# A change to a kernel

A Trainium2 kernel in raw Bass for eight cores. Each change is traced through the code before it is run; then its result is given, and at the end why.

## The inputs

From the reference program:

~~~python
D_MODEL = 1024
BATCH = 8
SEQ = 2048
DEPTH = 2
DEC_BATCH = 128
DEC_SEQ = 8
PAST_LEN = 16384
PAGE_SIZE = 128
LRU_WIDTH = 3 * D_MODEL // 2
LRU_BLOCKS = 8
LRU_BLOCK = LRU_WIDTH // LRU_BLOCKS
LRU_CONV = 4
LRU_C = 8.0
GLA_HEADS = 4
GLA_DK = D_MODEL // (2 * GLA_HEADS)
GLA_DV = D_MODEL // GLA_HEADS
GLA_RANK = 16
GLA_TAU = 16.0
GLA_CHUNK = 64
D_FF = ((8 * D_MODEL // 3 + 127) // 128) * 128
FFN_CONV = 3
NORM_EPS = 1e-6
IN_SIZES = (LRU_WIDTH, LRU_WIDTH, GLA_HEADS * GLA_DK, GLA_HEADS * GLA_DK, GLA_HEADS * GLA_DV,
            GLA_HEADS * GLA_DV, GLA_RANK, D_MODEL, D_MODEL)
N_IN = sum(IN_SIZES)
kernel_name = "hybrid_rglru_gla_convffn_adaln_step"
def setup_inputs(seed: int = 0) -> dict:
    key = jax.random.key(seed)
    ks = iter(jax.random.split(key, 40))
    f32 = jnp.float32
    def nrm(shape, scale=1.0):
        return jax.random.normal(next(ks), shape, f32) * scale
    D = D_MODEL
    a0 = jax.random.uniform(next(ks), (DEPTH, LRU_WIDTH), f32, 0.9, 0.999)
    s = a0 ** (1.0 / LRU_C)
    lam = jnp.log(s) - jnp.log1p(-s)
    return {
        'x_prompt': nrm((BATCH, SEQ, D)),
        'x_sample': nrm((DEC_BATCH, DEC_SEQ, D)),
        'c_prompt': nrm((BATCH, D)),
        'c_sample': nrm((DEC_BATCH, D)),
        'state_lru_h': nrm((DEPTH, DEC_BATCH, LRU_WIDTH)),
        'state_lru_conv': nrm((DEPTH, DEC_BATCH, LRU_CONV - 1, LRU_WIDTH)),
        'state_gla': nrm((DEPTH, DEC_BATCH, GLA_HEADS, GLA_DK, GLA_DV)),
        'state_ffn_conv': nrm((DEPTH, DEC_BATCH, FFN_CONV - 1, D_FF)),
        'ada_w': nrm((DEPTH, D, 6 * D), 0.3 * D ** -0.5),
        'ada_b': nrm((DEPTH, 6 * D), 0.01),
        'norm_mix_g': 1.0 + nrm((DEPTH, D), 0.02),
        'norm_ffn_g': 1.0 + nrm((DEPTH, D), 0.02),
        'w_in': nrm((DEPTH, D, N_IN), D ** -0.5),
        'lru_conv_w': nrm((DEPTH, LRU_CONV, LRU_WIDTH), LRU_CONV ** -0.5),
        'lru_conv_b': nrm((DEPTH, LRU_WIDTH), 0.01),
        'lru_wa': nrm((DEPTH, LRU_BLOCKS, LRU_BLOCK, LRU_BLOCK), LRU_BLOCK ** -0.5),
        'lru_ba': nrm((DEPTH, LRU_WIDTH), 0.01),
        'lru_wx': nrm((DEPTH, LRU_BLOCKS, LRU_BLOCK, LRU_BLOCK), LRU_BLOCK ** -0.5),
        'lru_bx': nrm((DEPTH, LRU_WIDTH), 0.01),
        'lru_lambda': lam,
        'gla_w_lr': nrm((DEPTH, GLA_RANK, GLA_HEADS * GLA_DK), GLA_RANK ** -0.5),
        'gla_b_lr': nrm((DEPTH, GLA_HEADS * GLA_DK), 0.01),
        'gla_norm_g': 1.0 + nrm((DEPTH, GLA_DV), 0.02),
        'w_branch_a': nrm((DEPTH, LRU_WIDTH, D), LRU_WIDTH ** -0.5),
        'w_branch_b': nrm((DEPTH, GLA_HEADS * GLA_DV, D), (GLA_HEADS * GLA_DV) ** -0.5),
        'w_out': nrm((DEPTH, D, D), D ** -0.5),
        'ffn_w_up': nrm((DEPTH, D, 2 * D_FF), D ** -0.5),
        'ffn_conv_w': nrm((DEPTH, FFN_CONV, D_FF), FFN_CONV ** -0.5),
        'ffn_conv_b': nrm((DEPTH, D_FF), 0.01),
        'ffn_w_down': nrm((DEPTH, D_FF, D), D_FF ** -0.5),
        'final_norm_g': 1.0 + nrm((D,), 0.02),
    }
~~~

## The kernel

This version passes the check below. Parts that the changes do not touch are left out, as marked.

~~~python
import numpy as np
from contextlib import ExitStack
import concourse.bass as bass
import concourse.mybir as mybir
from concourse.bass_utils import run_bass_kernel_spmd
F32 = mybir.dt.float32
BF16 = mybir.dt.bfloat16
AF = mybir.ActivationFunctionType
ALU = mybir.AluOpType
MUL, ADD = ALU.mult, ALU.add
NCORES = 8
D = 1024
# ... lines 13 to 18 left out
V_ADAB, V_GMIX, V_GFFN, V_LCW, V_LCB, V_LBA, V_LBX, V_LLAM, V_BLR, V_FCW, V_FCB, V_GFIN, NV = \
    0, 48, 56, 64, 112, 124, 136, 148, 160, 164, 230, 252, 260
GROUPS = [(0, 6, False), (6, 6, False), (12, 4, True)]
# ... lines 22 to 24 left out
BLOCKS = [[(0, 384, 384, 0), (384, 384, 384, 0)],
          [(0, 384, 384, 0), (384, 384, 384, 0)],
          [(0, 256, 256, 0), (256, 384, 256, 128)]]
GN = [768, 768, 640]
# ... lines 29 to 31 left out
    for g3 in range(4):
# ... lines 33 to 41 left out
class Sig:
# ... lines 43 to 47 left out
    def up(self, *key):
        assert key not in self.now, key
        self.n += self.step
        self.now[key] = self.n
        return self.sem, self.step
    def mark(self, *key):
        self.now[key] = self.n
    def at(self, *key):
        if self.book.final:
            return self.sem, self.known[key]
        return self.sem, self.step
class Ring:
    def __init__(self, tiles):
        self.tiles, self.i, self.free, self.place, self.was = tiles, 0, [None] * len(tiles), {}, {}
# ... lines 62 to 67 left out
        self.was[key] = self.free[i]
        self.free[i] = (sig, done)
    def of(self, *key):
        return self.tiles[self.place[key]]
    def before(self, *key):
        was = self.was[key]
        return was and was[0].at(*was[1])
class Banks:
# ... lines 76 to 78 left out
    def take(self, name, key, sig, *done):
        nums = self.RANGES[name]
        i = self.i.get(name, 0)
        self.i[name] = i + 1
        return self.take_bank(nums[i % len(nums)], key, sig, *done)
    def take_bank(self, i, key, sig, *done):
        was, self.free[i] = self.free[i], (sig, done)
        self.place[key] = i
        return self.tiles[i], was and was[0].at(*was[1])
    def of(self, *key):
        return self.tiles[self.place[key]]
# ... lines 90 to 96 left out
def v3(ap2, t):
    return ap2.rearrange("p (j t) -> p j t", t=t)
# ... lines 99 to 106 left out
def program(book):
# ... lines 108 to 140 left out
    with ExitStack() as ctx:
        def sb(name, shape, dt=F32):
            return ctx.enter_context(nc.sbuf_tensor(name, list(shape), dt))
# ... lines 144 to 150 left out
        U = sb("U", (128, 28 * NMAX), BF16)
        yAT = [U[:, 0:12 * n].rearrange("p (c n) -> p c n", n=n) for n in GN]
# ... lines 153 to 179 left out
        vec = [sb("vecs%d" % l, (128, NV)) for l in range(2)]
# ... lines 181 to 203 left out
        wlr = sb("wlr", (16, 512), BF16)
        lhs_t = smpT[:, 0:192].rearrange("p (c s) -> p c s", s=16)
        lcs_t = smpT[:, 192:768].rearrange("p (c s j) -> p c s j", s=16, j=3)
        ONF = ONB[:, :].bitcast(F32)
        fcs_t = ONF[:, 0:704].rearrange("p (c s j) -> p c s j", s=16, j=2)
# ... lines 209 to 215 stand in the diff
        epsc = sb("epsc", (128, 1))
        banks = Banks([ctx.enter_context(nc.psum_tensor("ps%d" % i, [128, 512], F32))[:, :] for i in range(8)])
        konst = sig("konst")
        in_vec, in_c, in_lri, in_wlr = sig("in_vec", 16), sig("in_c", 16), sig("in_lri", 16), sig("in_wlr", 16)
        in_x = [sig("in_x%d" % k, 16) for k in range(8)]
# ... lines 221 to 232 left out
        gla_pe, gla_act, gla_dve, gla_pool = sig("gla_pe"), sig("gla_act"), sig("gla_dve"), sig("gla_pool")
        lru_pe, lru_act, lru_dve, lru_pool = sig("lru_pe"), sig("lru_act"), sig("lru_dve"), sig("lru_pool")
# ... lines 235 to 237 left out
        def smp(g):
            return GROUPS[g][2]
        def ntile(g):
            return GROUPS[g][1] + (1 if smp(g) else 0)
        def unit(u):
            return u // 2, u % 2
# ... lines 244 to 247 left out
        def og_items(g, u):
            if smp(g):
                return [(4 * (u - 2) + cc, b) for cc in range(4) for b in range(2)] if u in (2, 3) else []
            return [(4 * (u % 2) + cc, u // 2 - 1) for cc in range(4)] if 1 < u < 6 else []
# ... lines 252 to 257 left out
        def tiles_at(g, u):
            return TA[g].get(u, [])
        def next_tile(g, u):
            return TA[g].get(u + 1, [])
# ... lines 262 to 278 left out
        kess, atms, ons, kms, qdms = Ring(kes_t), Ring(atm_t), Ring(on_t), Ring(km_t), Ring(qdm_t)
        s0fs = Ring([(s0f_t[i], s0_in[i], s0_out[i]) for i in range(4)])
        s0bs = Ring(s0b_t)
        Ts, Ms, Is, Gs, XCs = Ring(l_t[0:4]), Ring(l_t[4:8]), Ring(l_t[8:12]), Ring(l_t[12:16] + l_t[22:23]), Ring(l_t[16:22])
        xps = Ring([l_t[23][:, 0:192], l_t[23][:, 192:384]])
# ... lines 284 to 409 left out
        def proj(e, out, wv, col0, src, c0, w, kc=8):
# ... lines 411 to 502 left out
        def pe_mods(e, l, hs, name):
            if hs[0] == 0 and l == 0:
                e.wait_ge(*set_act.at("sc"))
            ps, was = banks.take(name, ("mods", l, hs[0]), mod_dve, l, hs[-1])
# ... lines 507 to 590 left out
        def dve_t(e, l, g, which, b, k):
            At = (A1, A2)[which][l]
            c0, w, pw, sw = BLOCKS[g][b]
# ... lines 594 to 602 left out
            if k == 7:
# ... lines 604 to 606 left out
                for k2 in range(8):
# ... lines 608 to 617 left out
                    e.tensor_tensor(out=v3(hT[:, k2, 3 + c0 + pw:3 + c0 + w], 8), in0=t3, in1=bc3(modT[l][:, 24 * which + k2, 1:17], 8),
                                    op=ADD).then_inc(*nrm_dve.up(l, g, which, "hs", k2))
        def act_h(e, l, g, which, b, k):
            c0, w, pw, sw = BLOCKS[g][b]
# ... lines 622 to 633 left out
        def dve_y(e, g, b, k):
# ... lines 635 to 639 left out
            e.scalar_tensor_tensor(out=xs, in0=xs, scalar=vec[1][:, V_GFIN + k:V_GFIN + k + 1], in1=rs[:, :w],
                                   op0=MUL, op1=MUL).then_inc(*nrm_dve.up(1, g, 2, "y", b, k))
# ... lines 642 to 656 left out
        def pe_lr(e, l, g, b):
# ... lines 658 to 661 left out
            ps, was = banks.take("H", ("lr", l, g, b), gla_act, l, g, "lr", b)
# ... lines 663 to 666 left out
        def pe_lg(e, l, g, b, h):
            c0, w = BLOCKS[g][b][0:2]
            ps, was = banks.take("GH"[1 - b], ("lg", l, g, b, h), gla_act, l, g, "e1", b, h)
# ... lines 670 to 675 left out
        def pe_qk(e, l, g, b, h):
            c0, w = BLOCKS[g][b][0:2]
            for name, freed in (("q", "qd"), ("k", "kd")):
# ... lines 679 to 681 left out
                ps, was = banks.take("GH"[1 - b], (name, l, g, b, h), gla_dve, l, g, freed, b, h)
                wait_if(e, was)
                proj(e, ps, slab_k(t, 8, 512), h * 128, hT, 3 + c0, w).then_inc(*gla_pe.up(l, g, name, b, h))
# ... lines 685 to 722 left out
        def dve_cum(e, l, g, b, h):
# ... lines 724 to 728 left out
            e.tensor_tensor_scan(out=gfs.of("cum", l, g, b, h)[:, :w], data0=Rp[:, :w], data1=gfs.of("e1", l, g, b, h)[:, :w], initial=0.0,
                                 op0=MUL, op1=ADD).then_inc(*gla_dve.up(l, g, "cum", b, h))
        def dve_qk(e, l, g, b, h):
            c0, w, pw, sw = BLOCKS[g][b]
            E1, E2 = gfs.of("E1", l, g, b, h), gfs.of("E2", l, g, b, h)
            e.wait_ge(*gla_act.at(l, g, "E2", b, h))
            e.tensor_copy(out=Dt[:, h, c0 // 128:(c0 + pw) // 128], in_=v3(E1[:, :pw], 128)[:, :, 127]).then_inc(*gla_dve.up(l, g, "Dt", b, h))
            if sw:
                e.tensor_copy(out=Ds[:, h, :], in_=v3(E1[:, pw:w], 8)[:, :, 7]).then_inc(*gla_dve.up(l, g, "Ds", h))
            e.wait_ge(*gla_pe.at(l, g, "q", b, h))
            e.scalar_tensor_tensor(out=QD[g][h][:, c0:c0 + w], in0=banks.of("q", l, g, b, h)[:, :w], scalar=float(DK) ** -0.5, in1=E1[:, :w],
                                   op0=MUL, op1=MUL).then_inc(*gla_dve.up(l, g, "qd", b, h))
            K = banks.of("k", l, g, b, h)
# ... lines 742 to 745 left out
            else:
# ... lines 747 to 749 left out
                e.tensor_tensor(out=e3, in0=e3, in1=bc3(Ds[:, h, :], 8), op=MUL).then_inc(*gla_dve.up(l, g, "E3", h))
                e.wait_ge(*gla_dve.at(l, g, "E3", h))
                e.tensor_tensor(out=kee[:, 128 * h:128 * h + 128], in0=K[:, pw:w], in1=E2[:, pw:w], op=MUL).then_inc(*gla_dve.up(l, g, "kd", b, h))
# ... lines 753 to 760 left out
        def pe_v(e, l, g, s, t):
# ... lines 762 to 765 left out
            ps, was = banks.take("HG"[s], ("v", l, g, s, t), gla_act, l, g, "v", s, t)
            wait_if(e, was)
            for k in range(8):
                mm = e.matmul(ps, lhsT=hT[:, k, 3 + t * 128:3 + (t + 1) * 128], rhs=wv[:, k, :], start=k == 0, stop=k == 7)
# ... lines 770 to 773 left out
        def pe_og(e, l, g, items):
            for (c, b) in items:
# ... lines 776 to 779 left out
                ps, was = banks.take("G", ("og", l, g, c, b), gla_act, l, g, "og", c, b)
                wait_if(e, was)
                proj(e, ps, slab_k(t_, 8, 512), c % 4 * 128, hT, 3 + c0, w).then_inc(*gla_pe.up(l, g, "og", c, b))
# ... lines 783 to 788 left out
        def pe_ta(e, l, g, t):
            cs = slice(t * 128, (t + 1) * 128)
            s_tile = t == GROUPS[g][1]
            AT, was = banks.take("G", ("at", l, g, t), gla_dve, l, g, "atm", t)
            wait_if(e, was)
            KT, was = banks.take("G", ("kt", l, g, t), gla_act, l, g, "kes", t)
            wait_if(e, was)
            for h in range(4):
                src = kee[:, 128 * h:128 * h + 128] if s_tile else KD[g][h][:, cs]
# ... lines 798 to 800 left out
            for h in range(4):
                mm = e.matmul(AT[:, 128 * h:128 * h + 128], lhsT=KD[g][h][:, cs], rhs=QD[g][h][:, cs], start=True, stop=True)
            mm.then_inc(*gla_pe.up(l, g, "at", t))
        def act_kes(e, l, g, t):
            wait_if(e, kess.before(l, g, t))
            e.wait_ge(*gla_pe.at(l, g, "kt", t))
            e.copy(out=kess.of(l, g, t), in_=banks.of("kt", l, g, t)[:, 0:256].bitcast(BF16)).then_inc(*gla_act.up(l, g, "kes", t))
        def dve_atm(e, l, g, t):
            wait_if(e, atms.before(l, g, t))
            e.wait_ge(*gla_pe.at(l, g, "at", t))
# ... lines 811 to 827 stand in the diff
                    O, was = banks.take("G", ("o", l, g, t, h // 2), gla_dve, l, g, "on", t, h + 1)
                    wait_if(e, was)
                osl = O[:, (h % 2) * 256:(h % 2) * 256 + 256]
                e.matmul(osl, lhsT=atm[:, 128 * h:128 * h + 128], rhs=vTM[g][:, t, h * 256:(h + 1) * 256], start=True, stop=False)
                if t > 0:
                    e.wait_ge(*gla_pool.at(l, g, "Sb", t - 1, h))
# ... lines 834 to 842 stand in the diff
                    e.wait_ge(*gla_pool.at(l, g, "Sb", t - 1, h))
                elif g > 0:
# ... lines 845 to 851 stand in the diff
        def pool_Sb(e, l, g, t):
            for h in range(4):
                e.wait_ge(*gla_pe.at(l, g, "o", t, h))
                e.wait_ge(*gla_dve.at(l, g, "S", t, h))
                e.tensor_scalar(out=Sbf[l][:, h, :], in0=S32[l][:, h, :], scalar1=Dt[:, h, t:t + 1], scalar2=None, op0=MUL).then_inc(*gla_pool.up(l, g, "Sb", t, h))
        def act_osq(e, l, g, t):
            po = 12 * (t % 2)
            s_tile = t == GROUPS[g][1]
            if t >= 2:
                e.wait_ge(*gla_dve.at(l, g, "on", t - 2, 3))
# ... lines 862 to 880 left out
        def dve_on(e, l, g, t):
            po = 12 * (t % 2)
            on = ons.of(l, g, t)
            wait_if(e, ons.before(l, g, t))
            e.wait_ge(*gla_act.at(l, g, "ors", t))
            for h in range(4):
                if t == GROUPS[g][1]:
                    O = os_t[h]
                else:
                    O = banks.of("o", l, g, t, h // 2)[:, (h % 2) * 256:(h % 2) * 256 + 256]
                e.scalar_tensor_tensor(out=on[:, h * 256:(h + 1) * 256], in0=O, scalar=ssq[:, po + 8 + h:po + 9 + h], in1=gn[l][:], op0=MUL, op1=MUL).then_inc(*gla_dve.up(l, g, "on", t, h))
        def pe_tn(e, l, g, t):
            on = ons.of(l, g, t)
            done = ("yt", l, g, t), gla_dve, l, g, "yB", t
            yps, was = banks.take("G", *done)
            wait_if(e, was)
            ypv = yps.bitcast(BF16).rearrange("p (c t) -> p c t", t=128)
            e.wait_ge(*gla_dve.at(l, g, "on", t, 3))
# ... lines 899 to 901 left out
        def dve_yB(e, l, g, t):
# ... lines 903 to 906 left out
            e.tensor_tensor(out=yb, in0=ypv, in1=yb, op=MUL).then_inc(*gla_dve.up(l, g, "yB", t))
# ... lines 908 to 922 left out
        def pool_sample(e, l, g, h, steps):
            t = GROUPS[g][1]
            kes = kess.of(l, g, t)
            if h == 0 and 0 in steps:
                e.wait_ge(*gla_act.at(l, g, "kes", t))
            if 0 in steps:
                wait_if(e, kms.before(l, h))
                e.tensor_tensor(out=v3(kms.of(l, h), 128), in0=bcm(kes[:, 128 * h:128 * h + 128], 4), in1=bc3(M4[:], 128),
                                op=MUL).then_inc(*gla_pool.up(l, g, "km", h))
# ... lines 932 to 936 left out
        def pe_sample(e, l, g, h, steps):
            t = GROUPS[g][1]
            atm, km, qdm = atms.of(l, g, t), v3(kms.of(l, h), 128), qdms.of(l, h)
            if 0 in steps:
                if h == 0:
                    e.wait_ge(*gla_dve.at(l, g, "atm", t))
# ... lines 943 to 949 left out
            for q in steps:
# ... lines 951 to 956 left out
                KV, was = banks.take("L", ("kvS", l, h, q), gla_dve, l, g, "Ss", h, q)
# ... lines 958 to 973 left out
        def dve_sample(e, l, g, h, steps):
            for q in steps:
                sf, land, _ = s0fs.of(l, h, q)
                KV = banks.of("kvS", l, h, q)
# ... lines 978 to 984 left out
        def pe_xl(e, l, g, u):
            g3, b = unit(u)
# ... lines 987 to 990 left out
            for ci in range(3):
                ps, was = banks.take("X", ("xl", l, g, u, ci), lru_dve, l, g, "conv", u, ci)
                wait_if(e, was)
                proj(e, ps, tiled_view(t, 0, ci, 8), 0, hT, c0, w + 3).then_inc(*lru_pe.up(l, g, "xl", u, ci))
        def pe_gates(e, l, g, u):
            g3, b = unit(u)
            w = BLOCKS[g][b][1]
            ta, _ = slab("xl%d" % g3, l, g)
            tx, _ = slab("gl%d" % g3, l, g)
            wa = ta[:, 3072:3968].rearrange("p (k n) -> p k n", n=128)
            wx = tx[:, 3072:3968].rearrange("p (k n) -> p k n", n=128)
            e.wait_ge(*lru_pool.at(l, g, "xcb", u, 2))
            for ci in range(3):
                c = 3 * g3 + ci
                prs = [(pi - 7 * g3, k - 3 * g3) for pi, (k, m) in enumerate(LRU_PAIRS) if m == c]
                for name, wv, freed in (("r", wa, "tr"), ("i", wx, "ti")):
                    ps, was = banks.take("L", (name, l, g, u, ci), lru_act, l, g, freed, u, ci)
                    wait_if(e, was)
                    for ii, (pi, k) in enumerate(prs):
                        mm = e.matmul(ps[:, :w], lhsT=wv[:, pi, :], rhs=xbs.of("xcb", l, g, u, k)[:, :w], start=ii == 0, stop=ii == len(prs) - 1)
                    mm.then_inc(*lru_pe.up(l, g, name, u, ci))
        def pe_gl(e, l, g, u, chunks):
            g3, b = unit(u)
            c0, w = BLOCKS[g][b][0:2]
            t, landed_ = slab("gl%d" % g3, l, g)
            if b == 0 and 0 in chunks:
                e.wait_ge(*landed_)
            for ci in chunks:
                ps, was = banks.take("L", ("gl", l, g, u, ci), lru_act, l, g, "ge", u, ci)
                wait_if(e, was)
                proj(e, ps, tiled_view(t, 0, ci, 8), 0, hT, 3 + c0, w).then_inc(*lru_pe.up(l, g, "gl", u, ci))
        def act_xs(e, l, g, u):
            g3, b = unit(u)
            c0, w, pw, sw = BLOCKS[g][b]
            if not sw:
                return
            for ci in range(3):
                c = 3 * g3 + ci
                xp3 = xps.of(l, g, u, ci)[:, 0:176].rearrange("p (j t) -> p j t", t=11)
                wait_if(e, xps.before(l, g, u, ci))
                if u == 1 and ci == 0:
                    e.wait_ge(*in_lc.at("lc", l))
                e.copy(out=xp3[:, :, 0:3], in_=lcs_t[:, c, :, :]).then_inc(*lru_act.up(l, g, "halo", u, ci))
                e.wait_ge(*lru_pe.at(l, g, "xl", u, ci))
# ... lines 1035 to 1068 stand in the diff
                wait_if(e, xbs.before("xcb", l, g, u, ci))
                e.wait_ge(*lru_dve.at(l, g, "tap", u, ci, 2))
                e.tensor_copy(out=xbs.of("xcb", l, g, u, ci)[:, :w], in_=XCs.of(l, g, u, ci)[:, :w]).then_inc(*lru_pool.up(l, g, "xcb", u, ci))
        def act_gelu(e, l, g, u, chunks):
            w = BLOCKS[g][u % 2][1]
            if u == 0 and 0 in chunks:
# ... lines 1075 to 1078 left out
            for ci in chunks:
                wait_if(e, Gs.before(l, g, u, ci))
                e.wait_ge(*lru_pe.at(l, g, "gl", u, ci))
                e.activation(out=Gs.of(l, g, u, ci)[:, :w], in_=banks.of("gl", l, g, u, ci)[:, :w],
                             func=AF.Gelu_apprx_tanh).then_inc(*lru_act.up(l, g, "ge", u, ci))
        def act_tanh(e, l, g, u):
            g3, b = unit(u)
            w = BLOCKS[g][b][1]
            dr = der[l]
            for ci in range(3):
                c = 3 * g3 + ci
                for name, done, ring, col in (("r", "tr", Ts, 28), ("i", "ti", Is, 40)):
# ... lines 1091 to 1094 left out
        def act_exps(e, l, g, u, after=None):
            g3, b = unit(u)
# ... lines 1097 to 1099 left out
            for ci in range(3):
                c = 3 * g3 + ci
                T, M = Ts.of(l, g, u, ci), Ms.of(l, g, u, ci)
                wait_if(e, Ms.before(l, g, u, ci))
                e.activation(out=M[:, :w], in_=T[:, :w], func=AF.Exp, scale=dr[:, 12 + c:13 + c], bias=dr[:, 12 + c:13 + c]).then_inc(*lru_act.up(l, g, "em", u, ci))
                e.wait_ge(*lru_act.at(l, g, "em", u, ci))
                e.activation(out=T[:, :w], in_=T[:, :w], func=AF.Exp, scale=dr[:, c:c + 1], bias=dr[:, c:c + 1]).then_inc(*lru_act.up(l, g, "ea", u, ci))
                if after:
                    after(ci)
        def act_sqrt(e, l, g, u):
            w = BLOCKS[g][u % 2][1]
# ... lines 1111 to 1155 stand in the diff
                pe_ss(e, *prev, 1, 7, 4)
            pe_lr(e, l, g, 0)
            pe_xl(e, l, g, 0)
            pe_heads(e, l, g, 0)
            pe_lr(e, l, g, 1)
            pe_xl(e, l, g, 1)
            for u in range(8):
                pe_gl(e, l, g, u, range(1 if og_items(g, u - 1)[3:] and not smp(g) else 0, 3))
# ... lines 1164 to 1170 stand in the diff
                if 0 < u < 7:
                    pe_xl(e, l, g, u + 1)
                for t in next_tile(g, u):
                    pe_ta(e, l, g, t)
                if u == 0:
# ... lines 1176 to 1178 left out
                elif u == 1:
                    for t in range(ntile(g)):
                        pe_v(e, l, g, 1, t)
                pe_og(e, l, g, og_items(g, u)[:3])
                if mods_br(l, g, u):
# ... lines 1184 to 1189 stand in the diff
                if smp(g) and u == 3:
                    pe_ta(e, l, g, GROUPS[g][1])
                for h in heads_s(g, u):
                    pe_sample(e, l, g, h, range(4))
        def act_branches(e, l, g):
# ... lines 1195 to 1208 left out
            for u in range(8):
                if heads_s(g, u - 1):
# ... lines 1211 to 1213 left out
                    for t in tiles_at(g, u):
                        act_osq(e, l, g, t)
                else:
                    act_gelu(e, l, g, u, [0, 1])
                    for t in tiles_at(g, u):
                        act_osq(e, l, g, t)
                    act_gelu(e, l, g, u, [2])
                act_tanh(e, l, g, u)
                for t in tiles_at(g, u):
                    act_ors(e, l, g, t)
# ... lines 1224 to 1231 stand in the diff
                    act_heads(e, l, g, 1)
                elif u == 1:
# ... lines 1234 to 1239 stand in the diff
                act_og(e, l, g, og_items(g, u))
                for m in GATES[g].get(u, []):
                    act_G(e, l, g, m)
                if smp(g) and u == 3:
                    act_kes(e, l, g, GROUPS[g][1])
            if smp(g):
                act_osq(e, l, g, GROUPS[g][1])
                act_ors(e, l, g, GROUPS[g][1])
        def dve_branches(e, l, g):
            if l == 1:
                for k in range(8):
                    dve_t(e, 1, g, 0, 1, k)
            elif g > 0:
                for k in range(8):
# ... lines 1254 to 1282 stand in the diff
                    dve_atm(e, l, g, GROUPS[g][1])
                for h in heads_s(g, u):
                    dve_sample(e, l, g, h, range(4))
            if smp(g):
                dve_on(e, l, g, GROUPS[g][1])
            for t in TN[g][8]:
                dve_yB(e, l, g, t)
        def pool_branches(e, l, g):
            def put(name):
                src, n = {"v": (dwqv, 4096), "og": (dwqv, 4096), "xl": (dwxl, 3968), "gl": (dwgl, 3968), "ab": (dwab, 2560)}[name[:-1]]
# ... lines 1293 to 1306 left out
            for u in range(1, 8):
                for h in heads_s(g, u - 1):
                    pool_sample(e, l, g, h, range(4, 8))
                for t in tiles_at(g, u):
# ... lines 1311 to 1346 left out
        def sp_branches_out(e, l, g):
            if smp(g):
                e.wait_ge(*lru_dve.at(l, g, "lho", 7, 2))
                e.wait_ge(*lru_act.at(l, g, "lc", 7, 2))
                e.dma_start(out=olhs[l], in_=lhs_t).then_inc(*out_lc.up("h", l))
                e.dma_start(out=olcs[l], in_=lcs_t).then_inc(*out_lc.up("c", l))
                e.wait_ge(*lru_dve.at(l, g, "yA", 7, 2))
# ... lines 1354 to 1358 left out
        def pe_G(e, l, g, m, name="all"):
# ... lines 1360 to 1366 left out
            for b in range(2):
                c0, w = BLOCKS[g][b][0:2]
                for i, x in enumerate("AB"):
                    ps, was = banks.take(name, ("g" + x, l, g, m, b), mrg_act, l, g, x, m, b)
                    wait_if(e, was)
                    proj(e, ps, tiled_view(t, off + 1024 * i, 0, 8), 0, hT, 3 + c0, w).then_inc(*mrg_pe.up(l, g, "g" + x, m, b))
# ... lines 1373 to 1380 left out
        def pe_merge(e, l, g):
# ... lines 1382 to 1385 left out
            for (m, b) in merge_order():
# ... lines 1387 to 1393 left out
                for k in range(12):
                    if m == 0 and k in (0, 9):
                        e.wait_ge(*lru_dve.at(l, g, "yA", (4 if k == 0 else 6) + b, 2))
# ... lines 1397 to 1405 left out
        def act_merge(e, l, g):
            if smp(g):
                for q in range(4, 8):
                    e.wait_ge(*s0fs.of(l, 3, q)[2].at(l, 3, q))
                e.wait_ge(*gla_dve.at(l, g, "on", GROUPS[g][1], 3))
            for m in range(0 if smp(g) else 2, 8):
                act_G(e, l, g, m)
        def dve_merge(e, l, g):
            for (m, b) in merge_order():
                c0, w = BLOCKS[g][b][0:2]
                for x in "AB":
# ... lines 1417 to 1419 left out
                    e.scalar_tensor_tensor(out=gt[:, :w], in0=gt[:, :w], scalar=1.0, in1=banks.of(x, l, g, m, b)[:, :w],
                                           op0=ADD, op1=MUL).then_inc(*mrg_dve.up(l, g, x, m, b))
                e.wait_ge(*mrg_dve.at(l, g, "B", m, b))
                e.tensor_tensor(out=mrgT[g][:, m, c0:c0 + w], in0=gfs.of("gA", l, g, m, b)[:, :w], in1=gfs.of("gB", l, g, m, b)[:, :w],
                                op=ADD).then_inc(*mrg_dve.up(l, g, "add", m, b))
        def pool_merge(e, l, g):
            e.wait_ge(*gla_pe.at(l, g, "oS", 3, 7) if smp(g) else gla_pe.at(l, g, "o", GROUPS[g][1] - 1, 3))
# ... lines 1427 to 1439 left out
        def dve_resid(e, l, g, name, mo, b, gate_off):
            c0, w, pw, sw = BLOCKS[g][b]
            ps = banks.of(name, l, g, mo, b)
# ... lines 1443 to 1447 left out
            if sw:
# ... lines 1449 to 1452 left out
                e.tensor_tensor(out=v3(tmp, 8), in0=v3(ps[:, pw:w], 8), in1=bc3(modT[l][:, gate_off + mo, 1:17], 8), op=MUL).then_inc(*prj_dve.up(l, g, name, "s", mo))
# ... lines 1454 to 1456 left out
        def pe_out(e, l, g):
# ... lines 1458 to 1460 left out
            for b in range(2):
                c0, w = BLOCKS[g][b][0:2]
                for mo in range(8):
                    ps, was = banks.take("out", ("out", l, g, mo, b), prj_dve, l, g, "out", mo, b)
# ... lines 1465 to 1540 left out
        def act_up(e, l, g):
            items = up_items()
            for i in range(len(items) + 1):
                if i < len(items):
                    f, b = items[i]
                    c0, w, pw, sw = BLOCKS[g][b]
                    ps = banks.of("ug", l, g, f, b)
# ... lines 1548 to 1552 left out
                    if sw:
                        xp3 = xps.of("fx", l, g, f)[:, 0:160].rearrange("p (j t) -> p j t", t=10)
# ... lines 1555 to 1567 left out
        def dve_up(e, l, g):
            items = up_items()
            cw = vec[l][:, V_FCW:V_FCW + 66]
            for i in range(len(items) + 2):
                if i < len(items):
                    f, b = items[i]
                    c0, w, pw, sw = BLOCKS[g][b]
                    ps = banks.of("ug", l, g, f, b)
                    cv = gfs.of("cv", l, g, f, b)
                    e.wait_ge(*ffn_act.at(l, g, "xs", f) if sw else ffn_act.at(l, g, "tap", f, b))
                    for j in (1, 0):
                        wj = cw[:, j * 22 + f:j * 22 + f + 1]
# ... lines 1580 to 1582 left out
                        if sw:
                            op.then_inc(*ffn_dve.up(l, g, "tapp", j, f))
                            xp3 = xps.of("fx", l, g, f)[:, 0:160].rearrange("p (j t) -> p j t", t=10)
# ... lines 1586 to 1614 left out
        def pe_dn(e, l, g):
            nn = next_norm(l, g)
            after = dn_sums()
            for (mo, b) in dn_order():
# ... lines 1619 to 1622 left out
                ps, was = banks.take("dn", ("dn", l, g, mo, b), prj_dve, l, g, "dn", mo, b)
# ... lines 1624 to 1835 left out
def kernel(x_prompt, x_sample, c_prompt, c_sample, state_lru_h, state_lru_conv, state_gla, state_ffn_conv,
# ... lines 1837 to 1843 left out
    vec = np.zeros((2, 128, NV), f32)
# ... lines 1845 to 1868 left out
    def retile(wm):
        wm = np.asarray(wm, f32)
        L, K, M = wm.shape
# ... lines 1872 to 1883 left out
    up = retile(ffn_w_up).reshape(2, 22, 2, 128, 1024).transpose(0, 1, 3, 2, 4)
# ... lines 1885 to 1908 left out
        for g, (t0, nt, smp) in enumerate(GROUPS):
# ... lines 1910 to 1936 left out
        for g, (t0, nt, smp) in enumerate(GROUPS):
# ... lines 1938 to 1950 left out
~~~

## The check

Each version is built for the chip and then run in the instruction-level simulator with its race detector on. The run must end, and the outputs must be finite and agree with the reference within bounds. A version can fail by a data race, a semaphore race, a deadlock, NaN or inf, wrong values, a read of memory that it has not written, or a refusal by the build. The simulator fills memory that was never written with NaN and refuses most reads of bytes that still belong to an earlier tile.

## Change 1, to the kernel above

~~~diff
--- before.py
+++ after.py
@@ -209,7 +209,7 @@
         fco_t = ONF[:, 704:1408].rearrange("p (c s j) -> p c s j", s=16, j=2)
         Dt = sb("Dt", (128, 4, 6))
         Ds = sb("Ds", (128, 4, 16))
-        hz = sb("hz", (128, 16))
+        hz = sb("hz", (128, 3, 16))
         ssq = sb("ssq", (128, 24))
         junk = sb("junk", (128, 256), BF16)
         warm = sb("warm", (128, 64))
@@ -811,17 +811,19 @@
             m = maskS if t == GROUPS[g][1] else maskP
             e.tensor_tensor(out=v3(atms.of(l, g, t)[:, :], 128), in0=v3(banks.of("at", l, g, t), 128), in1=bcm(m[:], 4),
                             op=MUL).then_inc(*gla_dve.up(l, g, "atm", t))
-        def pe_tb(e, l, g, t):
-            cs = slice(t * 128, (t + 1) * 128)
-            kes, atm = kess.of(l, g, t), atms.of(l, g, t)
+        def pe_kv(e, l, g, t):
+            kes = kess.of(l, g, t)
             e.wait_ge(*gla_act.at(l, g, "kes", t))
             e.wait_ge(*gla_act.at(l, g, "v", 1, ntile(g) - 1))
             for h in range(4):
                 if h % 2 == 0:
-                    KV, was = banks.take("G", ("kv", l, g, t, h // 2), gla_dve, l, g, "S", t, h + 1)
+                    KV, was = banks.take("X", ("kv", l, g, t, h // 2), gla_dve, l, g, "S", t, h + 1)
                     wait_if(e, was)
                 e.matmul(KV[:, (h % 2) * 256:(h % 2) * 256 + 256], lhsT=kes[:, 128 * h:128 * h + 128], rhs=vTM[g][:, t, h * 256:(h + 1) * 256],
                          start=True, stop=True).then_inc(*gla_pe.up(l, g, "kv", t, h))
+        def pe_o(e, l, g, t):
+            cs = slice(t * 128, (t + 1) * 128)
+            atm = atms.of(l, g, t)
             e.wait_ge(*gla_dve.at(l, g, "atm", t))
             for h in range(4):
                 if h % 2 == 0:
@@ -834,9 +836,9 @@
                 elif g > 0:
                     e.wait_ge(*gla_pool.at(l, g - 1, "Sb", GROUPS[g - 1][1] - 1, h))
                 e.matmul(osl, lhsT=QD[g][h][:, cs], rhs=Sbf[l][:, h, :], start=False, stop=True).then_inc(*gla_pe.up(l, g, "o", t, h))
-        def dve_S(e, l, g, t):
+        def dve_S(e, l, g, t, heads):
             S = S32[l]
-            for h in range(4):
+            for h in heads:
                 KV = banks.of("kv", l, g, t, h // 2)[:, (h % 2) * 256:(h % 2) * 256 + 256]
                 scal = Dt[:, h, t - 1:t] if t > 0 else 1.0
                 if t > 0:
@@ -845,7 +847,7 @@
                     e.wait_ge(*gla_dve.at(l, g - 1, "Sn", h))
                 e.wait_ge(*gla_pe.at(l, g, "kv", t, h | 1))
                 e.scalar_tensor_tensor(out=S[:, h, :], in0=S[:, h, :], scalar=scal, in1=KV, op0=MUL, op1=ADD).then_inc(*gla_dve.up(l, g, "S", t, h))
-            if t == GROUPS[g][1] - 1:
+            if t == GROUPS[g][1] - 1 and 3 in heads:
                 for h in range(4):
                     e.wait_ge(*gla_pool.at(l, g, "Sb", t, h))
                     e.tensor_scalar(out=S[:, h, :], in0=S[:, h, :], scalar1=Dt[:, h, t:t + 1], scalar2=None, op0=MUL).then_inc(*gla_dve.up(l, g, "Sn", h))
@@ -1035,34 +1037,44 @@
                 e.copy(out=xp3[:, :, 3:11], in_=v3(banks.of("xl", l, g, u, ci)[:, 3 + pw:3 + w], 8)).then_inc(*lru_act.up(l, g, "xs", u, ci))
                 e.wait_ge(*lru_act.at(l, g, "xs", u, ci))
                 e.copy(out=lcs_t[:, c, :, :], in_=xp3[:, :, 8:11]).then_inc(*lru_act.up(l, g, "lc", u, ci))
-        def dve_conv(e, l, g, u, chunks=range(3)):
+        def dve_conv(e, l, g, u, ci, j):
             g3, b = unit(u)
             c0, w, pw, sw = BLOCKS[g][b]
-            cw = vec[l][:, V_LCW:V_LCW + 48]
-            for ci in chunks:
-                c = 3 * g3 + ci
-                ps = banks.of("xl", l, g, u, ci)
-                xc = XCs.of(l, g, u, ci)
+            c = 3 * g3 + ci
+            ps, xc = banks.of("xl", l, g, u, ci), XCs.of(l, g, u, ci)
+            wj = vec[l][:, V_LCW + j * 12 + c:V_LCW + j * 12 + c + 1]
+            if j == 3:
                 wait_if(e, XCs.before(l, g, u, ci))
                 if (l, u) == (0, 0) and ci == 0:
                     e.wait_ge(*nrm_dve.at(l, g, 0, "free", 1))
                 e.wait_ge(*(lru_act.at(l, g, "xs", u, ci) if sw else lru_pe.at(l, g, "xl", u, ci)))
-                e.tensor_scalar(out=xc[:, :w], in0=ps[:, 3:3 + w], scalar1=cw[:, 36 + c:37 + c], scalar2=vec[l][:, V_LCB + c:V_LCB + c + 1],
+                e.tensor_scalar(out=xc[:, :w], in0=ps[:, 3:3 + w], scalar1=wj, scalar2=vec[l][:, V_LCB + c:V_LCB + c + 1],
                                 op0=MUL, op1=ADD).then_inc(*lru_dve.up(l, g, "tap", u, ci, 3))
-                for j in range(3):
-                    wj = cw[:, j * 12 + c:j * 12 + c + 1]
-                    e.wait_ge(*lru_dve.at(l, g, "tap", u, ci, j - 1 if j else 3))
-                    op = e.scalar_tensor_tensor(out=xc[:, :pw], in0=ps[:, j:j + pw], scalar=wj, in1=xc[:, :pw], op0=MUL, op1=ADD)
-                    if sw:
-                        xp3 = xps.of(l, g, u, ci)[:, 0:176].rearrange("p (j t) -> p j t", t=11)
-                        xs3 = v3(xc[:, pw:w], 8)
-                        op = e.scalar_tensor_tensor(out=xs3, in0=xp3[:, :, j:j + 8], scalar=wj, in1=xs3, op0=MUL, op1=ADD)
-                    op.then_inc(*lru_dve.up(l, g, "tap", u, ci, j))
+                return
+            e.wait_ge(*lru_dve.at(l, g, "tap", u, ci, j - 1 if j else 3))
+            op = e.scalar_tensor_tensor(out=xc[:, :pw], in0=ps[:, j:j + pw], scalar=wj, in1=xc[:, :pw], op0=MUL, op1=ADD)
+            if sw:
+                xp3 = xps.of(l, g, u, ci)[:, 0:176].rearrange("p (j t) -> p j t", t=11)
+                xs3 = v3(xc[:, pw:w], 8)
+                op = e.scalar_tensor_tensor(out=xs3, in0=xp3[:, :, j:j + 8], scalar=wj, in1=xs3, op0=MUL, op1=ADD)
+            op.then_inc(*lru_dve.up(l, g, "tap", u, ci, j))
+            if j == 2:
                 if sw:
                     if l == 1 and u == 1 and ci == 0:
                         e.wait_ge(*out_p.at("lc", 0))
                     e.tensor_copy(out=LHo[:, c, :], in_=ps[:, pw:pw + 3]).then_inc(*lru_dve.up(l, g, "LHo", u, ci))
                 lru_dve.mark(l, g, "conv", u, ci)
+        def dve_conv_woven(e, l, g, u, on=(), atm=()):
+            for ci, j in ((0, 3), (1, 3), (0, 0), (2, 3)):
+                dve_conv(e, l, g, u, ci, j)
+            for t in on:
+                dve_on(e, l, g, t)
+            for ci, j in ((0, 1), (1, 0), (0, 2), (2, 0), (1, 1), (2, 1)):
+                dve_conv(e, l, g, u, ci, j)
+            for t in atm:
+                dve_atm(e, l, g, t)
+            for ci, j in ((1, 2), (2, 2)):
+                dve_conv(e, l, g, u, ci, j)
         def pool_xcb(e, l, g, u):
             w = BLOCKS[g][u % 2][1]
             for ci in range(3):
@@ -1111,45 +1123,68 @@
             for ci in range(3):
                 M = Ms.of(l, g, u, ci)
                 e.activation(out=M[:, :w], in_=M[:, :w], func=AF.Sqrt, scale=-1.0, bias=1.0).then_inc(*lru_act.up(l, g, "sq", u, ci))
-        def dve_scan(e, l, g, u, ci):
+        def dve_m1(e, l, g, u, ci):
             g3, b = unit(u)
             c0, w, pw, sw = BLOCKS[g][b]
-            c = 3 * g3 + ci
-            T, M, I_, G, xc = [r.of(l, g, u, ci) for r in (Ts, Ms, Is, Gs, XCs)]
+            T, M, I_ = Ts.of(l, g, u, ci), Ms.of(l, g, u, ci), Is.of(l, g, u, ci)
             e.wait_ge(*lru_act.at(l, g, "sq", u, ci))
             if g == 0 and b == 0:
                 e.memset(M[:, 0:1], 1.0).then_inc(*lru_dve.up(l, g, "one", u, ci))
                 e.wait_ge(*lru_dve.at(l, g, "one", u, ci))
             e.scalar_tensor_tensor(out=M[:, :w], in0=I_[:, :w], scalar=1.0, in1=M[:, :w], op0=ADD, op1=MUL).then_inc(*lru_dve.up(l, g, "m1", u, ci))
-            e.wait_ge(*lru_dve.at(l, g, "m1", u, ci))
-            e.scalar_tensor_tensor(out=M[:, :w], in0=M[:, :w], scalar=0.5, in1=xc[:, :w], op0=MUL, op1=MUL).then_inc(*lru_dve.up(l, g, "m2", u, ci))
-            e.wait_ge(*lru_pool.at(l, g, "xcb", u, ci))
             if sw:
-                a3, b3 = v3(T[:, pw:w], 8), v3(M[:, pw:w], 8)
                 if u == 1 and ci == 0:
                     e.wait_ge(*in_lc.at("lc", l))
-                if (u, ci) != (1, 0):
-                    pu, pc = (u, ci - 1) if ci else (u - 2, 2)
-                    e.wait_ge(*lru_dve.at(l, g, "h1", pu, pc))
-                e.tensor_tensor(out=hz[:], in0=a3[:, :, 0], in1=lhs_t[:, c, :], op=MUL).then_inc(*lru_dve.up(l, g, "h0", u, ci))
+                if u > 1:
+                    e.wait_ge(*lru_dve.at(l, g, "h1", u - 2, ci))
+                e.tensor_tensor(out=hz[:, ci, :], in0=v3(T[:, pw:w], 8)[:, :, 0], in1=lhs_t[:, 3 * g3 + ci, :],
+                                op=MUL).then_inc(*lru_dve.up(l, g, "h0", u, ci))
+        def dve_m2(e, l, g, u, ci):
+            w, pw, sw = BLOCKS[g][u % 2][1:4]
+            T, M = Ts.of(l, g, u, ci), Ms.of(l, g, u, ci)
+            e.wait_ge(*lru_dve.at(l, g, "m1", u, ci))
+            e.scalar_tensor_tensor(out=M[:, :w], in0=M[:, :w], scalar=0.5, in1=XCs.of(l, g, u, ci)[:, :w], op0=MUL,
+                                   op1=MUL).then_inc(*lru_dve.up(l, g, "m2", u, ci))
+            if sw:
                 e.wait_ge(*lru_dve.at(l, g, "h0", u, ci))
-                e.tensor_tensor(out=b3[:, :, 0], in0=b3[:, :, 0], in1=hz[:], op=ADD).then_inc(*lru_dve.up(l, g, "h1", u, ci))
-                e.memset(a3[:, :, 0:1], 0.0).then_inc(*lru_dve.up(l, g, "a0", u, ci))
-                e.wait_ge(*lru_dve.at(l, g, "a0", u, ci))
-                e.tensor_tensor_scan(out=xc[:, pw:w], data0=T[:, pw:w], data1=M[:, pw:w], initial=0.0, op0=MUL, op1=ADD).then_inc(*lru_dve.up(l, g, "scans", u, ci))
+                e.memset(v3(T[:, pw:w], 8)[:, :, 0:1], 0.0).then_inc(*lru_dve.up(l, g, "a0", u, ci))
+        def dve_scan(e, l, g, u, ci):
+            g3, b = unit(u)
+            c0, w, pw, sw = BLOCKS[g][b]
+            c = 3 * g3 + ci
+            T, M, xc = Ts.of(l, g, u, ci), Ms.of(l, g, u, ci), XCs.of(l, g, u, ci)
+            e.wait_ge(*lru_pool.at(l, g, "xcb", u, ci))
             e.wait_ge(*lru_dve.at(l, g, "m2", u, ci))
+            if sw:
+                b3 = v3(M[:, pw:w], 8)
+                e.tensor_tensor(out=b3[:, :, 0], in0=b3[:, :, 0], in1=hz[:, ci, :], op=ADD).then_inc(*lru_dve.up(l, g, "h1", u, ci))
             if b > 0:
                 e.wait_ge(*lru_dve.at(l, g, "hs", u - 1, ci))
             elif g > 0:
                 e.wait_ge(*lru_dve.at(l, g - 1, "hs", u + 1, ci))
             e.tensor_tensor_scan(out=xc[:, :pw], data0=T[:, :pw], data1=M[:, :pw], initial=HS[l][:, c:c + 1],
-                                 op0=MUL, op1=ADD).then_inc(*lru_dve.up(l, g, "scan", u, ci))
+                                 op0=MUL, op1=ADD).then_inc(*lru_dve.up(l, g, "scanp", u, ci))
+            if sw:
+                e.wait_ge(*lru_dve.at(l, g, "h1", u, ci))
+                e.tensor_tensor_scan(out=xc[:, pw:w], data0=T[:, pw:w], data1=M[:, pw:w], initial=0.0, op0=MUL,
+                                     op1=ADD).then_inc(*lru_dve.up(l, g, "scans", u, ci))
+            lru_dve.mark(l, g, "scan", u, ci)
+        def dve_hs(e, l, g, u, ci):
+            g3, b = unit(u)
+            c0, w, pw, sw = BLOCKS[g][b]
+            c = 3 * g3 + ci
+            xc = XCs.of(l, g, u, ci)
             e.wait_ge(*lru_dve.at(l, g, "scan", u, ci))
             e.tensor_copy(out=HS[l][:, c:c + 1], in_=xc[:, pw - 1:pw]).then_inc(*lru_dve.up(l, g, "hs", u, ci))
             if sw:
                 e.tensor_copy(out=lhs_t[:, c, :], in_=v3(xc[:, pw:w], 8)[:, :, 7]).then_inc(*lru_dve.up(l, g, "lho", u, ci))
+        def dve_yA(e, l, g, u, ci):
+            g3, b = unit(u)
+            c0, w = BLOCKS[g][b][0:2]
+            e.wait_ge(*lru_dve.at(l, g, "scan", u, ci))
             e.wait_ge(*lru_act.at(l, g, "ge", u, ci))
-            e.tensor_tensor(out=yAT[g][:, c, c0:c0 + w], in0=xc[:, :w], in1=G[:, :w], op=MUL).then_inc(*lru_dve.up(l, g, "yA", u, ci))
+            e.tensor_tensor(out=yAT[g][:, 3 * g3 + ci, c0:c0 + w], in0=XCs.of(l, g, u, ci)[:, :w], in1=Gs.of(l, g, u, ci)[:, :w],
+                            op=MUL).then_inc(*lru_dve.up(l, g, "yA", u, ci))
         def pe_branches(e, l, g):
             prev = (1, g, 0) if l == 1 else (1, g - 1, 2) if g > 0 else None
             if prev:
@@ -1164,7 +1199,9 @@
                 for h in heads_s(g, u - 1):
                     pe_sample(e, l, g, h, range(4, 8))
                 for t in tiles_at(g, u):
-                    pe_tb(e, l, g, t)
+                    if not og_items(g, u - 1)[3:] or smp(g):
+                        pe_kv(e, l, g, t)
+                    pe_o(e, l, g, t)
                 for t in TN[g].get(u, []):
                     pe_tn(e, l, g, t)
                 pe_gates(e, l, g, u)
@@ -1184,6 +1221,8 @@
                     pe_mods(e, l, [h for h, _ in mods_br(l, g, u)], "L")
                 if og_items(g, u) and not smp(g):
                     pe_gl(e, l, g, u + 1, [0])
+                    for t in next_tile(g, u):
+                        pe_kv(e, l, g, t)
                 pe_og(e, l, g, og_items(g, u)[3:])
                 for m in GATES[g].get(u, []):
                     pe_G(e, l, g, m, "G")
@@ -1224,8 +1263,6 @@
                 act_exps(e, l, g, u, (lambda ci: act_v(e, l, g, 0, 2 + ci)) if u == 0 else None)
                 if 0 < u < 7:
                     act_xs(e, l, g, u + 1)
-                for t in next_tile(g, u):
-                    act_kes(e, l, g, t)
                 if u == 0:
                     for t in range(5, ntile(g)):
                         act_v(e, l, g, 0, t)
@@ -1234,6 +1271,8 @@
                     for t in range(3):
                         act_v(e, l, g, 1, t)
                 act_sqrt(e, l, g, u)
+                for t in next_tile(g, u):
+                    act_kes(e, l, g, t)
                 if u == 1:
                     for t in range(3, ntile(g)):
                         act_v(e, l, g, 1, t)
@@ -1254,29 +1293,43 @@
                     dve_y(e, g - 1, 1, k)
             def conv_0(h):
                 if h < 3:
-                    dve_conv(e, l, g, 0, [h])
+                    for j in (3, 0, 1, 2):
+                        dve_conv(e, l, g, 0, h, j)
             dve_heads(e, l, g, 0, conv_0)
-            dve_conv(e, l, g, 1)
+            dve_conv_woven(e, l, g, 1)
             dve_heads(e, l, g, 1)
             for u in range(1, 9):
+                dve_m1(e, l, g, u - 1, 0)
+                dve_m1(e, l, g, u - 1, 1)
+                dve_m2(e, l, g, u - 1, 0)
+                dve_m1(e, l, g, u - 1, 2)
+                dve_m2(e, l, g, u - 1, 1)
                 dve_scan(e, l, g, u - 1, 0)
+                dve_m2(e, l, g, u - 1, 2)
                 for h in heads_s(g, u - 1):
                     dve_sample(e, l, g, h, range(4, 8))
                 for t in tiles_at(g, u):
-                    dve_S(e, l, g, t)
+                    dve_S(e, l, g, t, range(2))
+                dve_hs(e, l, g, u - 1, 0)
                 dve_scan(e, l, g, u - 1, 1)
+                dve_yA(e, l, g, u - 1, 0)
+                for t in tiles_at(g, u):
+                    dve_S(e, l, g, t, range(2, 4))
+                dve_hs(e, l, g, u - 1, 1)
+                dve_scan(e, l, g, u - 1, 2)
+                dve_yA(e, l, g, u - 1, 1)
                 if u < 8:
                     for t in TN[g].get(u, []):
                         dve_yB(e, l, g, t)
-                dve_scan(e, l, g, u - 1, 2)
-                for t in tiles_at(g, u):
-                    dve_on(e, l, g, t)
-                for t in next_tile(g, u):
-                    dve_atm(e, l, g, t)
+                dve_hs(e, l, g, u - 1, 2)
+                dve_yA(e, l, g, u - 1, 2)
+                if u < 7:
+                    dve_conv_woven(e, l, g, u + 1, tiles_at(g, u), next_tile(g, u))
+                else:
+                    for t in tiles_at(g, u):
+                        dve_on(e, l, g, t)
                 for h in heads_s(g, u):
                     dve_qdm(e, l, g, h)
-                if u < 7:
-                    dve_conv(e, l, g, u + 1)
                 for h, _ in mods_br(l, g, u):
                     dve_mod(e, l, h)
                 if smp(g) and u == 3:
~~~

### Trace

1. Diff in order.
- `hz` becomes (128, 3, 16), one slot per `ci`.
- `pe_tb` splits into `pe_kv` and `pe_o`; the KV banks move from "G" to "X".
- `dve_S` takes `heads`; the `Sn` tail runs only when 3 is in `heads`.
- `dve_conv` becomes one tap per call; `dve_conv_woven` interleaves three chunks with `dve_on` and `dve_atm`.
- `dve_scan` splits into `dve_m1`, `dve_m2`, `dve_scan`, `dve_hs`, `dve_yA`.
- PE: `pe_kv` runs early, after `pe_gl(u + 1, [0])`, or late, before `pe_o`.
- ACT: `act_kes` for the next tile moves behind `act_v(1, 0..2)` and `act_sqrt`.
- The DVE unit loop is reordered.

2. `hz`: 48 fp32 against 16, 128 bytes more per partition; no space question. `h0` writes `hz[:, ci, :]`. Before it, for u > 1, stands `e.wait_ge(*lru_dve.at(l, g, "h1", u - 2, ci))`, the previous reader of that slot. With sw only for odd u, u = 1 has no predecessor and u = 3, 5, 7 wait on 1, 3, 5. Closed.

3. Does zeroing T race with `h0`? `dve_m2` waits on "h0" before the memset "a0". `dve_scan` issues `h1` after "m2", and the sample scan waits on "h1". On the one cumulative `lru_dve` count, "h1" lies above "a0", so that wait covers the memset. `h1` touches only M[pw:], while the prompt scan reads M[:pw]. That order holds.

4. Does a scan overwrite xc under a reader? m2 reads xc, and the scan waits on "m2" and on the Pool's "xcb". `dve_hs` and `dve_yA` wait on "scan", marked after the last scan, sample scan included. HS is read by the next scan behind "hs" of u-1 (b > 0) or of the previous group. `lho` writes `lhs_t` after "scan", and `h0` was done before it. Nothing is left open here.

5. Is each KV produced exactly once? `og_items` for groups 0 and 1 has four items at u = 2..5, so `[3:]` is nonempty there. The early `pe_kv` runs at those u for `next_tile`; the late branch skips exactly when `og_items(g, u - 1)[3:]` is nonempty and the group is not the sample group. In group 2 every call is late. The two conditions complement each other.

6. S order with one tile: S heads 0..1 wait on `kv` key `h | 1` = 1, and heads 2..3 on 3. The pool's `Sb` loop waits S(t, 0), then upward; DVE issues 0, 1, then 2, 3. `Sn` follows head 3 and waits on Sb. No cycle.

7. The woven conv: can its third chunk arrive? DVE issues (0,3), (1,3), (0,0), then (2,3). Tap (2,3) waits on `lru_pe "xl"` of chunk 2 (or on "xs", which itself waits on it). PE takes three X banks per unit for `xl`, each freed for its next user by its own chunk's "conv". "conv" of chunk 0 is marked only after (0,2), which stands behind (2,3).
With two X banks, chunk 2 would take chunk 0's bank, PE would wait for conv(u,0), and DVE would stand at (2,3): a cycle. The old chunk-by-chunk order had none. With three X banks each chunk has its own bank. `RANGES` is left out, so this ordering needs X to be at least 3.

8. KV in X, taking X = 3: late kv waits on conv(u) or an older holder, finished by DVE at the end of trip u-1. `pe_xl(u + 1)` waits on conv(u) and on S(t) of trip u, whose inputs PE has already issued. Early kv at u = 3 waits on conv(4); the woven call needs xl(4), the O of trip 3 and `at` of the next tile, all issued earlier on PE. Closed for X = 3.

9. G with KV removed. `pe_ta(next)` may wait on "on" of tile t, which DVE issues inside the woven call after four taps. Those need xl(u+1), and PE issues `pe_xl` before `pe_ta`. `dve_atm(next)` comes after `dve_on`. Closed.

10. The moved `act_kes`. PE at u = 1 runs `pe_ta` for each tile of `next_tile(g, 1)`, then `pe_v(e, l, g, 1, t)` for every t. `"HG"[s]` with s = 1 gives "G". The KT bank is taken with done = `gla_act ... "kes", t`, and its next taker does `wait_if(e, was)`.
ACT at u = 1 used to do `act_kes` first. It now runs `act_v` for t = 0, 1, 2, then `act_sqrt`, then `act_kes`. Does a V of t ≤ 2 need KT's bank?

11. Run the rotation with i the next G index: AT = i, KT = i+1, v0 = i+2, v1 = i+3, v2 = i+4.
- Three banks: v1 falls on AT's bank, freed by `dve_atm`, which DVE reaches. v2 falls on KT's bank, freed by "kes". PE stops before v(1,2). ACT stops in `act_v(1, 2)`, which needs v(1,2), and `act_kes` stands behind it. That is a cycle.
- Two banks: v1 is the one that falls on KT's bank; same cycle.
- Four banks: v2 falls on AT's own bank at i+4 and v3 on KT's; `act_v(1, 3)` comes after `act_kes`, so there is no cycle.

Correction to the first bullet's premise: it presumes that TA has a tile at u = 2, and that line is left out. The frame supports it: six tiles, PE trips ending at 7, `TN[g][8]` as the last transpose, and late kv after u = 1 allowed by the condition.

12. The two counts together. There are eight tensors `ps0..ps7`. Step 7 needs X ≥ 3 and step 11 needs G ≥ 4. If L, X and G are disjoint, L would have one bank, although `pe_gates` alternates r and i through L, with `gl` and the sample KV there as well. A split of 3 + 2 + 3 deadlocks at step 11, and 2 + 2 + 4 at step 7. Only 3 + 1 + 4, or overlapping ranges, escapes both. The diff does not touch `RANGES`, and its line is unseen.

13. Remaining places. The DVE waits between dependent taps are present: (c, j) waits on tap j-1 or 3. "conv" is marked after `LHo`. `dve_yB` of trip u needs `pe_tn` of trip u, fed by "on" from trip u-2. On PSUM, the Trainium skill's page on the partial sum buffer makes two engines on one bank and quadrant an error; every retake here carries its `was` wait, so a collision does not follow. `scalar_tensor_tensor` with KV as its one PSUM input keeps the operand kinds it had.

14. Weighing. Values, memory and races close on the printed lines. What remains is a wait cycle among PE and ACT at u = 1, the third V transfer behind KT's bank, or, for two X banks, among PE and DVE. Either would be certain on every schedule under its bank split. The unseen `RANGES` and TA leave room for a pass, in which case the riskiest access would be v(1,2) in G, closed by a fourth bank. The forecast is a deadlock.

Verdict before the run: it deadlocks (chance of passing: 37 in 100).

### Result

The version deadlocked.

~~~text
DeadlockException: Deadlock detected!
simulate(): machine quiescent with 5 timeline(s) still parked — deadlock:
  Core 0: PE waits for ACT, ACT waits for PE.
  Core 0: PE is stuck at I-670 (EventSemaphore, just before kernel.py:769): gla_act (Sem156) is 42 and must be >= 44. ACT I-21882 (TensorCopy, kernel.py:773) would add 1, but comes 1 instruction after I-21881, where ACT is stuck; 571 more instructions would add to it.
  Core 0: ACT is stuck at I-21881 (EventSemaphore, just before kernel.py:773): gla_pe (Sem155) is 36 and must be >= 37. PE I-678 (Matmult, kernel.py:769) would add 1, but comes 8 instructions after I-670, where PE is stuck; 777 more instructions would add to it.
  Core 0: DVE is stuck at I-28966 (EventSemaphore, just before kernel.py:523): mod_pe (Sem149) is 8 and must be >= 9. PE I-723 (Matmult, kernel.py:517) would add 1, but comes 53 instructions after I-670, where PE is stuck; 39 more instructions would add to it.
  Core 0: SP is stuck at I-39704 (EventSemaphore, just before kernel.py:554): lru_dve (Sem161) is 54 and must be >= 228. DVE I-28971 (TensorScalarPtr, kernel.py:1134) would add 1, but comes 5 instructions after I-28966, where DVE is stuck; 1409 more instructions would add to it.
  Core 0: PL is stuck at I-37971 (EventSemaphore, just before kernel.py:500): gla_pe (Sem155) is 36 and must be >= 40. PE I-678 (Matmult, kernel.py:769) would add 1, but comes 8 instructions after I-670, where PE is stuck; 777 more instructions would add to it.
~~~

## Trying a fix

Step 11, three-bank case: `gla_act` 44 is `kes`, `gla_pe` 37 is v(1,2). At u = 1 `act_kes` must precede `act_v`. Same slip elsewhere: `xps` has two slots, so sample chunk 2 likely waits for chunk 0's taps, which the weave puts behind (2, 3).

~~~diff
--- before.py
+++ after.py
@@ -1066,13 +1066,13 @@
                 lru_dve.mark(l, g, "conv", u, ci)
         def dve_conv_woven(e, l, g, u, on=(), atm=()):
-            for ci, j in ((0, 3), (1, 3), (0, 0), (2, 3)):
+            for ci, j in ((0, 3), (1, 3), (0, 0)):
                 dve_conv(e, l, g, u, ci, j)
             for t in on:
                 dve_on(e, l, g, t)
-            for ci, j in ((0, 1), (1, 0), (0, 2), (2, 0), (1, 1), (2, 1)):
+            for ci, j in ((0, 1), (1, 0), (0, 2), (2, 3), (1, 1), (2, 0)):
                 dve_conv(e, l, g, u, ci, j)
             for t in atm:
                 dve_atm(e, l, g, t)
-            for ci, j in ((1, 2), (2, 2)):
+            for ci, j in ((1, 2), (2, 1), (2, 2)):
                 dve_conv(e, l, g, u, ci, j)
         def pool_xcb(e, l, g, u):
@@ -1269,9 +1269,12 @@
                     act_heads(e, l, g, 1)
                 elif u == 1:
+                    for t in next_tile(g, u):
+                        act_kes(e, l, g, t)
                     for t in range(3):
                         act_v(e, l, g, 1, t)
                 act_sqrt(e, l, g, u)
-                for t in next_tile(g, u):
-                    act_kes(e, l, g, t)
+                if u != 1:
+                    for t in next_tile(g, u):
+                        act_kes(e, l, g, t)
                 if u == 1:
                     for t in range(3, ntile(g)):
~~~

PE issues `kt` before any v(1, t), so ACT can free KT's bank first; other trips keep the late `act_kes`. `lru_dve` at 54 means the conv of unit 2 finished, so X holds three banks. With (2, 3) behind (0, 2), two `xps` slots suffice, and of ACT `dve_on` needs only work that precedes `act_xs`. No space is added. The remaining risk is a wait in the left-out sample lines; a pass is likely. Chance of passing: 83 in 100.

The patched version deadlocked.

~~~text
DeadlockException: Deadlock detected!
simulate(): machine quiescent with 5 timeline(s) still parked — deadlock:
  Core 0: PE waits for ACT, ACT waits for DVE, DVE waits for PE.
  Core 0: PE is stuck at I-15481 (EventSemaphore, just before kernel.py:962): lru_act (Sem160) is 668 and must be >= 669. ACT I-26598 (Activation, kernel.py:1094) would add 1, but comes 2 instructions after I-26596, where ACT is stuck; 267 more instructions would add to it.
  Core 0: ACT is stuck at I-26596 (EventSemaphore, just before kernel.py:1094): lru_dve (Sem161) is 1029 and must be >= 1035. DVE I-34805 (TensorCopy, kernel.py:1178) would add 1, but comes 18 instructions after I-34787, where DVE is stuck; 434 more instructions would add to it.
[cut]
~~~

### A second try, on top of the first

The first fault is gone: the run reaches layer 0, group 2, trip 4, where a second fault that it hid shows. The DVE row is cut. PE at 962, likely the bank wait of `pe_sample`, needs `lru_act` 669. That is ACT's next activation at 1094, the last chunk's gelu. ACT waits for `lru_dve` 1035. From 1029 come `hs` 1030, `lho` 1031, `h1`, `scanp`, `scans` to 1034, then `yA` of chunk 0: `Gs` has five slots, so chunk 2 reuses it. DVE stands before line 1178, likely in `dve_sample`, which needs PE. The change moved that `yA` from the old `dve_scan` to behind `dve_sample`. It must precede it. Moving `dve_sample` behind `dve_S` would block, since PE issues kv after `pe_sample`.

~~~diff
--- before.py
+++ after.py
@@ -1310,11 +1310,11 @@
                 dve_scan(e, l, g, u - 1, 0)
                 dve_m2(e, l, g, u - 1, 2)
+                dve_hs(e, l, g, u - 1, 0)
+                dve_yA(e, l, g, u - 1, 0)
                 for h in heads_s(g, u - 1):
                     dve_sample(e, l, g, h, range(4, 8))
                 for t in tiles_at(g, u):
                     dve_S(e, l, g, t, range(2))
-                dve_hs(e, l, g, u - 1, 0)
                 dve_scan(e, l, g, u - 1, 1)
-                dve_yA(e, l, g, u - 1, 0)
                 for t in tiles_at(g, u):
                     dve_S(e, l, g, t, range(2, 4))
~~~

`dve_hs` and `dve_yA` of chunk 0 need only its scan and a gelu of the previous trip, so DVE reaches 1035 without PE. ACT then frees the bank, and PE feeds `dve_sample`. `hs` still precedes `yA`, so the count still covers the copies out of xc. No space is added. The remaining risk is a further wait in the left-out sample or gate lines of group 2; the printed order closes. Chance of passing: 82 in 100.

The patched version passed the check.

The pass confirms the three edits together: they cure the waits, though the patched version was not run on a chip, and the tap reorder rests on a guessed `xps` release and was not run alone. It gives up the late `act_kes` at u = 1, the early (2, 3) in the weave, and `dve_sample` and `dve_S` between chunk 0's scan and its `dve_hs`. "must precede `act_v`": only `act_v(1, 2)` needs it. "X holds three banks": at least three. "DVE reaches 1035 without PE": in the patched order that `yA` comes at 1032, and 1035 still stands behind `dve_sample`. That DVE stood in `dve_sample` and that `yA` frees the `Gs` slot are read from the counts, since the DVE row is cut and the ring's release is left out. A sixth `Gs` slot, if space allows, should also serve (not run).

## Why change 1 failed

The rule comes from the code: a release of a bank or ring slot must not stand behind a wait on the slot's next user, directly or through other engines. Before the change `act_kes` preceded `act_v`, each chunk's taps ended before the next chunk began, and the old `dve_scan` issued `yA` of chunk 0 before `dve_sample`.

The second fault breaks the same rule through three engines: the gelu slot's release stood behind `dve_sample`, whose bank needed that gelu.

These are real semaphore waits on in-order instruction streams, so a chip would hang as well (not run).

The trace in hindsight. Steps 10 and 11 decided the first run: the three-bank line, "v2 falls on KT's bank, freed by "kes"", is what the counts show. Step 2's "u = 1 has no predecessor" holds in layer 0 only: layer 1 reuses `hz` after unit 7 of layer 0. That does no harm, because the sample scan of that unit had already waited on "h1".

The bank counts rested on the left-out `RANGES`, and the tile at u = 2 on the left-out TA. The result settles G as three here. DVE had likely reached `dve_mod`, past woven units 1 and 2, so the two-bank X cycle of step 7 did not occur.

Step 7 named "xs" but did not count `xps`, a ring of two slots. In sample blocks chunk 2's `act_xs` likely waits for chunk 0's slot, which taps (0,1) and (0,2) still read behind (2,3). So the "Closed" of step 9 likely fails for those blocks. That cycle was not run: the first patch already put (2,3) behind (0,2).

Step 4 took `dve_yA` as a reader of xc and did not count the five `Gs` slots that it frees. So step 14's "What remains" missed the wait cycle of the second run.

To carry over. When the release of a bank or ring slot is moved later on one engine, run the rotation to its next taker and check that the release does not stand behind a wait for that taker's result, directly or through another engine.
